# Shared-expert up products split by token group and interleaved with the router phase, with new PSUM banks for the logits and the second shared product

A Trainium2 kernel in raw Bass, reviewed for correctness before it was run.

## The reference

~~~python
import math
import jax, jax.numpy as jnp
from jax import lax
import numpy as np
D_MODEL = 1024
BATCH = 1
SEQ = 128
DEPTH = 1
DEC_BATCH = 1
DEC_SEQ = 128
PAST_LEN = 128
GRID_W = 64
HGRN_HEADS = 4
HGRN_HEAD_DIM = 128
HGRN_WIDTH = HGRN_HEADS * HGRN_HEAD_DIM
HGRN_CHUNK = 64
FOURIER_GROUPS = 4
FOURIER_GROUP_DIM = 64
FOURIER_WIDTH = FOURIER_GROUPS * FOURIER_GROUP_DIM
CONV_GROUPS = 4
CONV_WIDTH = 256
CONV_K = 3
N_BRANCHES = 3
IN_SPLITS = (HGRN_WIDTH, HGRN_WIDTH, HGRN_WIDTH, HGRN_WIDTH, HGRN_WIDTH, FOURIER_WIDTH, CONV_WIDTH, CONV_WIDTH, CONV_WIDTH, N_BRANCHES * D_MODEL)
IN_COLS = sum(IN_SPLITS)
N_EXPERTS = 64
TOP_K = 8
D_EXPERT = 256
D_SHARED = 256
ROUTED_SCALE = 2.5
ALPHA = (2 * DEPTH) ** 0.25
BETA = (8 * DEPTH) ** -0.25
LN_EPS = 1e-6
RMS_EPS = 1e-6
F_MIN = 1e-30
kernel_name = 'hybrid_hgrn2_fnet_conv_moe_diffusion_step'
F32 = jnp.float32
def _layer_norm(x, gain=None, bias=None):
    xf = x.astype(F32)
    xc = xf - jnp.mean(xf, axis=-1, keepdims=True)
    y = xc * lax.rsqrt(jnp.mean(xc * xc, axis=-1, keepdims=True) + LN_EPS)
    if gain is not None:
        y = y * gain + bias
    return y.astype(x.dtype)
def _grid_pos_emb(rows, dtype):
    t = jnp.arange(rows * GRID_W)
    r = (t // GRID_W).astype(F32)
    col = (t % GRID_W).astype(F32)
    quarter = D_MODEL // 4
    omega = 1.0 / (10000.0 ** (jnp.arange(quarter, dtype=F32) / quarter))
    ar = r[:, None] * omega
    ac = col[:, None] * omega
    return jnp.concatenate([jnp.sin(ar), jnp.cos(ar), jnp.sin(ac), jnp.cos(ac)], axis=-1).astype(dtype)
def _gated_chunk_scan(q, k, v, log_f, s0):
    bsz, nh, T, _ = q.shape
    dv = v.shape[-1]
    n_chunks = T // HGRN_CHUNK
    def to_chunks(a):
        a = a.reshape(bsz, nh, n_chunks, HGRN_CHUNK, a.shape[-1])
        return jnp.moveaxis(a, 2, 0)
    causal = jnp.tril(jnp.ones((HGRN_CHUNK, HGRN_CHUNK), dtype=bool))[:, :, None]
    def step(S, chunk):
        qc, kc, vc, lfc = chunk
        b = jnp.cumsum(lfc, axis=2)
        diff = jnp.where(causal, b[:, :, :, None, :] - b[:, :, None, :, :], 0.0)
        decay = jnp.where(causal, jnp.exp(diff), 0.0)
        scores = jnp.einsum('bhtd,bhtsd->bhts', qc, decay * kc[:, :, None, :, :])
        o = jnp.einsum('bhts,bhsv->bhtv', scores, vc) + jnp.einsum('bhtd,bhdv->bhtv', qc * jnp.exp(b), S)
        g = b[:, :, -1:, :]
        S = jnp.exp(g[:, :, 0, :, None]) * S + jnp.einsum('bhsd,bhsv->bhdv', kc * jnp.exp(g - b), vc)
        return S, o
    s_final, o = lax.scan(step, s0, (to_chunks(q), to_chunks(k), to_chunks(v), to_chunks(log_f)))
    o = jnp.moveaxis(o, 0, 2).reshape(bsz, nh, T, dv)
    return o, s_final
def _hgrn2_branch(u_q, u_i, u_f_fwd, u_f_bwd, u_g, lb, norm_g, s0):
    bsz, T, _ = u_q.shape
    def heads(a):
        return a.astype(F32).reshape(bsz, T, HGRN_HEADS, HGRN_HEAD_DIM).transpose(0, 2, 1, 3)
    def flip(a):
        return a[:, :, ::-1]
    q = heads(jax.nn.silu(u_q.astype(F32)))
    v = heads(u_i)
    s0 = s0.astype(F32)
    outs = []
    finals = []
    for d, u_f in enumerate((u_f_fwd, u_f_bwd)):
        z = u_f.astype(F32)
        lbd = lb[d]
        f = lbd + (1.0 - lbd) * jax.nn.sigmoid(z)
        log_f = jnp.log(jnp.maximum(f, F_MIN))
        k = (1.0 - lbd) * jax.nn.sigmoid(-z)
        qd, kd, vd, lfd = q, heads(k), v, heads(log_f)
        if d == 1:
            qd, kd, vd, lfd = flip(qd), flip(kd), flip(vd), flip(lfd)
        o, s_fin = _gated_chunk_scan(qd, kd, vd, lfd, s0[:, d])
        if d == 1:
            o = flip(o)
        outs.append(o)
        finals.append(s_fin)
    o = (outs[0] + outs[1]).transpose(0, 2, 1, 3)
    o = o * lax.rsqrt(jnp.mean(o * o, axis=-1, keepdims=True) + RMS_EPS)
    o = o.reshape(bsz, T, HGRN_WIDTH) * norm_g * jax.nn.silu(u_g.astype(F32))
    return o.astype(u_q.dtype), jnp.stack(finals, axis=1)
def _fourier_branch(u):
    bsz, T, _ = u.shape
    z = u.astype(F32).reshape(bsz, T, FOURIER_GROUPS, FOURIER_GROUP_DIM)
    z = jnp.fft.fft2(z, axes=(1, 3), norm='ortho').real
    return z.reshape(bsz, T, FOURIER_WIDTH).astype(u.dtype)
def _short_conv_branch(u_b, u_c, u_h, conv_w):
    z = u_c * u_h
    zp = jnp.pad(z, ((0, 0), (1, 1), (0, 0)))
    y = conv_w[0] * zp[:, :-2] + conv_w[1] * zp[:, 1:-1] + conv_w[2] * zp[:, 2:]
    return u_b * y
def _moe(h, w_router, b_router, w_exp_gate, w_exp_up, w_exp_down, w_sh_gate, w_sh_up, w_sh_down):
    scores = jax.nn.sigmoid(jnp.einsum('btd,de->bte', h.astype(F32), w_router.astype(F32)))
    _, idx = lax.top_k(scores + b_router.astype(F32), TOP_K)
    sel = jnp.take_along_axis(scores, idx, axis=-1)
    wts = ROUTED_SCALE * sel / (jnp.sum(sel, axis=-1, keepdims=True) + 1e-20)
    gate = jnp.sum(jax.nn.one_hot(idx, N_EXPERTS, dtype=F32) * wts[..., None], axis=-2).astype(h.dtype)
    hid = jax.nn.silu(jnp.einsum('btd,edf->btef', h, w_exp_gate)) * jnp.einsum('btd,edf->btef', h, w_exp_up)
    routed = jnp.einsum('btef,efd->btd', hid * gate[..., None], w_exp_down)
    shared = (jax.nn.silu(h @ w_sh_gate) * (h @ w_sh_up)) @ w_sh_down
    return routed + shared
def _trunk_layer(x, cond, s0, lb, w_ada, b_ada, w_in, b_gate, hgrn_norm, conv_w, w_proj_hgrn, w_proj_fourier,
                 w_proj_conv, w_out, ln1_g, ln1_b, ln2_g, ln2_b, w_router, b_router, w_exp_gate, w_exp_up,
                 w_exp_down, w_sh_gate, w_sh_up, w_sh_down):
    bsz, T, _ = x.shape
    mod = jax.nn.silu(cond) @ w_ada + b_ada
    sh1, sc1, g1, sh2, sc2, g2 = [m[:, None, :] for m in jnp.split(mod, 6, axis=-1)]
    h = _layer_norm(x) * (1.0 + sc1) + sh1
    u = h @ w_in
    uq, ui, uff, ufb, ug, ufour, ucb, ucc, uch, ugate = jnp.split(u, np.cumsum(IN_SPLITS)[:-1], axis=-1)
    a, s_final = _hgrn2_branch(uq, ui, uff, ufb, ug, lb, hgrn_norm, s0)
    f = _fourier_branch(ufour)
    cv = _short_conv_branch(ucb, ucc, uch, conv_w)
    gates = jax.nn.sigmoid(ugate + b_gate).reshape(bsz, T, N_BRANCHES, D_MODEL)
    merged = (gates[:, :, 0] * (a @ w_proj_hgrn) + gates[:, :, 1] * (f @ w_proj_fourier)
              + gates[:, :, 2] * (cv @ w_proj_conv))
    x = _layer_norm(ALPHA * x + g1 * (merged @ w_out), ln1_g, ln1_b)
    h = _layer_norm(x) * (1.0 + sc2) + sh2
    ffn = _moe(h, w_router, b_router, w_exp_gate, w_exp_up, w_exp_down, w_sh_gate, w_sh_up, w_sh_down)
    x = _layer_norm(ALPHA * x + g2 * ffn, ln2_g, ln2_b)
    return x, s_final
def setup_inputs(seed: int = 0) -> dict:
    key = jax.random.key(seed)
    ks = iter(jax.random.split(key, 32))
    def nrm(shape, scale):
        return scale * jax.random.normal(next(ks), shape, F32)
    D = D_MODEL
    return {
        'x_prompt': nrm((BATCH, SEQ, D), 1.0),
        'x_sample': nrm((DEC_BATCH, DEC_SEQ, D), 1.0),
        'c': nrm((DEC_BATCH, D), 1.0),
        'state_hgrn': nrm((DEC_BATCH, DEPTH, 2, HGRN_HEADS, HGRN_HEAD_DIM, HGRN_HEAD_DIM), 0.5),
        'c_ctx': nrm((D,), 1.0),
        'w_ada': nrm((DEPTH, D, 6 * D), D ** -0.5),
        'b_ada': nrm((DEPTH, 6 * D), 0.02),
        'w_in': nrm((DEPTH, D, IN_COLS), D ** -0.5),
        'b_gate': nrm((DEPTH, N_BRANCHES * D), 0.02),
        'hgrn_lb': nrm((DEPTH, 2, HGRN_WIDTH), 1.0),
        'hgrn_norm': 1.0 + nrm((DEPTH, HGRN_WIDTH), 0.02),
        'conv_w': nrm((DEPTH, CONV_K, CONV_WIDTH), CONV_K ** -0.5),
        'w_proj_hgrn': nrm((DEPTH, HGRN_WIDTH, D), HGRN_WIDTH ** -0.5),
        'w_proj_fourier': nrm((DEPTH, FOURIER_WIDTH, D), FOURIER_WIDTH ** -0.5),
        'w_proj_conv': nrm((DEPTH, CONV_WIDTH, D), CONV_WIDTH ** -0.5),
        'w_out': nrm((DEPTH, D, D), BETA * D ** -0.5),
        'ln1_g': 1.0 + nrm((DEPTH, D), 0.02),
        'ln1_b': nrm((DEPTH, D), 0.02),
        'ln2_g': 1.0 + nrm((DEPTH, D), 0.02),
        'ln2_b': nrm((DEPTH, D), 0.02),
        'w_router': nrm((DEPTH, D, N_EXPERTS), D ** -0.5),
        'b_router': nrm((DEPTH, N_EXPERTS), 0.01),
        'w_exp_gate': nrm((DEPTH, N_EXPERTS, D, D_EXPERT), D ** -0.5),
        'w_exp_up': nrm((DEPTH, N_EXPERTS, D, D_EXPERT), D ** -0.5),
        'w_exp_down': nrm((DEPTH, N_EXPERTS, D_EXPERT, D), BETA * D_EXPERT ** -0.5),
        'w_sh_gate': nrm((DEPTH, D, D_SHARED), D ** -0.5),
        'w_sh_up': nrm((DEPTH, D, D_SHARED), D ** -0.5),
        'w_sh_down': nrm((DEPTH, D_SHARED, D), BETA * D_SHARED ** -0.5),
    }
def reference(x_prompt, x_sample, c, state_hgrn, c_ctx, w_ada, b_ada, w_in, b_gate, hgrn_lb, hgrn_norm, conv_w,
              w_proj_hgrn, w_proj_fourier, w_proj_conv, w_out, ln1_g, ln1_b, ln2_g, ln2_b, w_router, b_router,
              w_exp_gate, w_exp_up, w_exp_down, w_sh_gate, w_sh_up, w_sh_down):
    lb_sm = jax.nn.softmax(hgrn_lb.astype(F32), axis=0)
    lb_all = jnp.cumsum(lb_sm, axis=0) - lb_sm[:1]
    rows = x_sample.shape[1] // GRID_W
    xc = x_prompt
    xs = x_sample + _grid_pos_emb(rows, x_sample.dtype)[None]
    zero_state = jnp.zeros((x_prompt.shape[0], 2, HGRN_HEADS, HGRN_HEAD_DIM, HGRN_HEAD_DIM), F32)
    ctx_cond = c_ctx[None, :]
    new_states = []
    for l in range(DEPTH):
        lw = (w_ada[l], b_ada[l], w_in[l], b_gate[l], hgrn_norm[l], conv_w[l], w_proj_hgrn[l],
              w_proj_fourier[l], w_proj_conv[l], w_out[l], ln1_g[l], ln1_b[l], ln2_g[l], ln2_b[l],
              w_router[l], b_router[l], w_exp_gate[l], w_exp_up[l], w_exp_down[l], w_sh_gate[l],
              w_sh_up[l], w_sh_down[l])
        xc, s_ctx = _trunk_layer(xc, ctx_cond, zero_state, lb_all[l], *lw)
        new_states.append(s_ctx)
        xs, _ = _trunk_layer(xs, c, state_hgrn[:, l], lb_all[l], *lw)
    state_hgrn_new = jnp.stack(new_states, axis=1)
    return (xc, xs, state_hgrn_new)
_drawn_inputs = setup_inputs
def setup_inputs(seed=0):
    import zlib
    import numpy as np
    out = dict(_drawn_inputs(seed))
    spreads = {}
    factors = {'state_hgrn': 8.0, 'b_gate': 3.844, 'hgrn_norm': 2.837, 'ln2_g': 2.9, 'ln2_b': 2.841}
    for name, (base, spread) in spreads.items():
        noise = np.random.default_rng([zlib.crc32(name.encode()), seed]).standard_normal(out[name].shape)
        drawn = base * np.exp(spread * noise) if base else spread * noise
        out[name] = __import__('jax').numpy.asarray(drawn.astype(out[name].dtype))
    for name, factor in factors.items():
        out[name] = (out[name] * factor).astype(out[name].dtype)
    return out
~~~

## The kernel before

This version passed the check below.

Parts that the change does not touch are left out, as marked.

~~~python
from contextlib import ExitStack
import numpy as np
import concourse.bass as bass
from concourse import mybir
from concourse.alu_op_type import AluOpType as ALU
F32 = mybir.dt.float32
F32R = mybir.dt.float32r
I32 = mybir.dt.int32
U8 = mybir.dt.uint8
ACT = mybir.ActivationFunctionType
AXX = mybir.AxisListType.X
P = 128
D = 1024
KD = D // P
G = 2
TOK = G * P
HEADS, DK = 4, 128
HW = HEADS * DK
FGD = 64
FW = 256
CW = 256
NB = 3
N_EXP, TOP_K, DE = 64, 8, 256
ROUTED_SCALE = 2.5
ALPHA = 2 ** 0.25
LN_EPS = 1e-6
RMS_EPS = 1e-6
F_MIN = 1e-30
LN_SPLIT = 2.0 ** -60
BANK = 512
COL_GROUPS, COLS = 4, 32
LEVELS = [64, 32, 16, 8, 4, 2, 1]
N_MASK = 2 * len(LEVELS) + 1
SLOTS = 64
MAX_CHUNKS = TOK // SLOTS
MAX_ITEMS = 96
ITEMS_PER_TURN = 4
ACT_TILES, DVE_TILES = [0, 2, 4, 6, 7], [1, 3, 5]
CST_COLS = {}
def shape_constants():
# ... lines 41 to 52 left out
    put("slot_no", np.tile(np.arange(SLOTS) + 1.0, 2)[None].repeat(P, 0))
# ... lines 54 to 81 left out
CST, CST_KEEP, MASKS, POS = shape_constants()
RING = 3
CH_BYTES = KD * BANK
ADA_EARLY = [0, 1, 2, 3]
ADA_LATE = [4, 5, 6, 7, 8, 9]
ADA_LAST = [10, 11]
ADA_ROWS = ADA_LATE + ADA_LAST
IN_ORDER = [2, 3, 0, 1, 4, 5, 6, 7, 8, 9, 10, 11, 12]
MIDDLE = ([("in", c) for c in IN_ORDER[:6]]
          + [chunk for c, a in zip(IN_ORDER[6:12], ADA_LATE) for chunk in (("in", c), ("ada", a))]
          + [("in", c) for c in IN_ORDER[12:]])
CHUNKS = ([("ada", c) for c in ADA_EARLY] + MIDDLE
          + [("proj_hgrn", 0), ("proj_fc", 0), ("out", 0), ("out", 1)] + [("ada", c) for c in ADA_LAST]
          + [("shared_up", 0), ("shared_down", 0)])
CHUNK_NO = {c: n for n, c in enumerate(CHUNKS)}
CHUNK_DMAS = {"ada": 1, "in": 1, "proj_hgrn": 1, "proj_fc": 2, "out": 1, "shared_up": 2, "shared_down": 1}
# ... lines 98 to 100 left out
RAW = 2 * RING
def raw_slot(p):
    return (p[1] + 2) % RAW
BRANCH_ORDER = [1, 2, 0]
PRODUCTS = ([("ada", c) for c in ADA_EARLY]
# ... lines 106 to 110 left out
PRODUCT_NO = {p: n for n, p in enumerate(PRODUCTS)}
N_ROT = 3
# ... lines 113 to 129 left out
STEPS = [(d, g, n) for d in range(2) for g in range(G) for n in range(len(LEVELS))] + \
        [(None, g, None) for g in range(G)]
SCRATCH = ([("mod", c) for c in ADA_EARLY] + [("h", g, a) for g in range(G) for a in range(2)]
# ... lines 133 to 139 left out
SCRATCH_NO = {u: n for n, u in enumerate(SCRATCH)}
STAGES = ["scan output", "final keys", "final states", "fourier", "turn scan output"]
STEP_FROM = PRODUCT_NO[("in", 4, 0)]
# ... lines 143 to 156 left out
def hybrid_layer(nc, x_prompt, x_sample, c, state_hgrn, c_ctx, w_ada, b_ada, w_in, b_gate, hgrn_lb, hgrn_norm,
# ... lines 158 to 161 left out
    with ctx:
        def sem(name):
            return ctx.enter_context(nc.semaphore(name))
        mixer_sbuf, experts_sbuf = ExitStack(), ExitStack()
        def keep(name, shape, dt=F32):
            return ctx.enter_context(nc.sbuf_tensor(name, shape, dt))
        def mix(name, shape, dt=F32):
            return mixer_sbuf.enter_context(nc.sbuf_tensor(name, shape, dt))
        def moe(name, shape, dt=F32):
            return experts_sbuf.enter_context(nc.sbuf_tensor(name, shape, dt))
# ... lines 172 to 245 left out
        mod_dram = nc.dram_tensor("mod_dram", [G, 4 * D], F32).ap()
        mixer_sbuf.close()
        raw = ring[:, :, :].rearrange("p r n -> p (r n)").rearrange("p (s n) -> p s n", s=RAW)
        PIECE = 2 * D
        N_SPLIT = 4
# ... lines 251 to 265 left out
        y_lo = moe("y_lo", [P, 2, BANK], F32R)
        hid_sh = moe("hid_sh", [P, 2, TOK])
        silu_sh = moe("silu_sh", [P, TOK])
        w_rt = moe("w_rt", [P, KD, N_EXP])
        b_rt = moe("b_rt", [P, N_EXP])
        score = moe("score", [P, G, N_EXP])
# ... lines 272 to 288 left out
        bank = [ctx.enter_context(nc.psum_tensor(f"bank{n}", [P, BANK], F32)) for n in range(8)]
        product_bank, scratch_bank, o_bank = bank[0:3], bank[3:5], bank[5:7]
        acc_bank = [bank[5], bank[6], bank[7], bank[0]]
        gu_bank, turn_bank, y_bank = bank[1], bank[2], bank[3:5]
        gather_bank = [bank[n] for n in (1, 2, 3, 4, 1, 2, 3, 4, 2)]
        ring_in = [sem(f"ring_in{n}") for n in range(RING)]
        chunk_used = sem("chunk_used")
        cond_in, cst_in, x_in, small_in = sem("cond_in"), sem("cst_in"), sem("x_in"), sem("small_in")
        b_ada_in = [sem("b_ada_in0"), sem("b_ada_in1")]
# ... lines 298 to 301 left out
        cond_ready, cond_pad_ready = sem("cond_ready"), sem("cond_pad_ready")
        product_ready = sem("product_ready")
        bank_free = [sem(f"bank_free{n}") for n in range(N_ROT)]
        scratch_ready = sem("scratch_ready")
# ... lines 306 to 312 left out
        start_exp_ready, start_q_ready = sem("start_exp_ready"), sem("start_q_ready")
        end_diff_ready, end_exp_ready, end_key_ready = sem("end_diff_ready"), sem("end_exp_ready"), sem("end_key_ready")
        conv_ready = sem("conv_ready")
        gate_ready = sem("gate_ready")
        o_ready, square_ready, ms_ready, rms_ready = sem("o_ready"), sem("square_ready"), sem("ms_ready"), sem("rms_ready")
        a_ready = sem("a_ready")
        merged_ready = sem("merged_ready")
        ln1_in = sem("ln1_in")
        state_stored = sem("state_stored")
        silu_sh_ready = sem("silu_sh_ready")
        dve_step, act_step = sem("dve_step"), sem("act_step")
        def evacuated(product):
            n = PRODUCT_NO[product]
            return bank_free[n % N_ROT], n // N_ROT + 1
        def read_out(use):
            n = SCRATCH_NO[use]
            return scratch_free[n % 2], n // 2 + 1
        def rotating(product):
            return product_bank[PRODUCT_NO[product] % N_ROT]
        def scratch(use):
            return scratch_bank[SCRATCH_NO[use] % 2]
        mixer_done = sem("mixer_done")
        router_in, ln2_in = sem("router_in"), sem("ln2_in")
        h_lo_ready = sem("h_lo_ready")
        split_ready = sem("split_ready")
        chosen_ready, counted, listed = sem("chosen_ready"), sem("counted"), sem("listed")
        table_ready = sem("table_ready")
        piece_in = [sem(f"piece_in{n}") for n in range(RAW)]
        hi_ready, piece_used = sem("hi_ready"), sem("piece_used")
        low_up_ready, low_down_ready = sem("low_up_ready"), sem("low_down_ready")
        pick_ready, gathered = sem("pick_ready"), sem("gathered")
        x_act_ready, x_dve_ready = sem("x_act_ready"), sem("x_dve_ready")
        slot_gate_ready = sem("slot_gate_ready")
        gu_lo_ready, gu_sum_ready = sem("gu_lo_ready"), sem("gu_sum_ready")
        silu_ready, hid_ready = sem("silu_ready"), sem("hid_ready")
        turned, hid_hi_ready, hid_lo_ready, put_back_ready = sem("turned"), sem("hid_hi_ready"), sem("hid_lo_ready"), sem("put_back_ready")
        y0_ready, y_hi_ready, y_lo_ready, scattered = sem("y0_ready"), sem("y_hi_ready"), sem("y_lo_ready"), sem("scattered")
        split_free = sem("split_free")
        moe_done, out_ready, out_stored = sem("moe_done"), sem("out_ready"), sem("out_stored")
        def tile_out(j, k):
            s, tiles = (x_act_ready, ACT_TILES) if k in ACT_TILES else (x_dve_ready, DVE_TILES)
            return s, val(len(tiles) * j + tiles.index(k) + 1)
        def tok(g):
            return slice(g * P, (g + 1) * P)
        def rows8(w):
# ... lines 358 to 367 left out
        def _(sp):
            def weights(n, chunk):
# ... lines 370 to 384 left out
                elif kind == "out":
                    sp.dma_start(by_k, tiles(w_out[0])[:, :, cols]).then_inc(s, 16)
                elif kind == "shared_up":
                    half = slot.rearrange("p (b k n) -> p b k n", b=2, k=KD)
                    sp.dma_start(half[:, 0], rows8(w_sh_gate[0])).then_inc(s, 16)
# ... lines 390 to 394 left out
            for n, chunk in enumerate(CHUNKS):
                if n >= RING:
                    sp.wait_ge(chunk_used, n - RING + 1)
                weights(n, chunk)
                if n == 0:
# ... lines 400 to 428 left out
            def free(kind, n, p):
# ... lines 430 to 434 left out
                else:
                    sp.wait_ge(chunk_used, len(CHUNKS) - RING + 1 + p // 2)
            more_turns = turns_after_first(sp)
            def turn(j, first):
# ... lines 439 to 463 left out
        def _(pool):
# ... lines 465 to 505 left out
            spread(2, scale2)
            nc.gpsimd.drain().then_inc(mixer_done, 1)
            for n in range(late, len(ADA_ROWS)):
                store_row(n)
# ... lines 510 to 529 left out
        def _(act):
# ... lines 531 to 537 left out
            def deviation(n):
                act.wait_ge(var_ready, n + 1)
                nc.scalar.activation(std[:, :], vareps[:, :], ACT.Sqrt).then_inc(std_ready, 1)
            def from_scratch(use, out, func=ACT.Copy):
                n = SCRATCH_NO[use]
                act.wait_ge(scratch_ready, n + 1)
# ... lines 544 to 546 left out
            for c in ADA_EARLY:
                act.wait_ge(product_ready, PRODUCT_NO[("ada", c)] + 1)
                if c >= 2:
                    act.wait_ge(scratch_ready, SCRATCH_NO[("mod", c - 2)] + 1)
                nc.scalar.activation(mod_part[:, c % 2], rotating(("ada", c))[:, :], ACT.Copy).then_inc(evacuated(("ada", c))[0], 1)
                if c < 2:
                    deviation(c)
# ... lines 554 to 564 left out
            def product_out(at):
                _, c, h = at
                n = PRODUCT_NO[at]
                act.wait_ge(product_ready, n + 1)
                b = rotating(at)
                pair = b[:, :].rearrange("p (a t) -> p a t", a=2)
# ... lines 571 to 591 left out
            def stage(name):
                if name == "scan output":
# ... lines 594 to 596 left out
                    for d in range(2):
                        nc.scalar.activation(lev_e[:, d], fgate[:, d, :, tok(1)], ACT.Exp).then_inc(start_exp_ready, 1)
                    for d in range(2):
                        act.wait_ge(end_diff_ready, d + 1)
# ... lines 601 to 639 left out
            for g in range(G):
                from_scratch(("a", g), a_t[:, :, tok(g)])
            act.wait_ge(*evacuated(("in", 12, 1)))
            gate_values(0)
            gate_values(1)
            for g in range(G):
                for a in range(2):
                    from_scratch(("merged", g, a), h_t[:, 4 * a:4 * a + 4, tok(g)])
            act.wait_ge(merged_ready, 2 * G)
            act.dma_start(ln1_rows[0], row(ln1_g[0])).then_inc(ln1_in, 16)
            act.dma_start(ln1_rows[1], row(ln1_b[0])).then_inc(ln1_in, 16)
            act.wait_ge(state_stored, 32)
            act.drain().then_inc(mixer_done, 1)
            for n in (2, 3):
                deviation(n)
            act.wait_ge(mixer_done, 4)
            act.dma_start(w_rt[:, :, :], rows8(w_router[0])).then_inc(router_in, 16)
            act.dma_start(b_rt[:, :], row(b_router[0])).then_inc(router_in, 16)
            act.dma_start(ln2_rows[0][:, :], row(ln2_g[0])).then_inc(ln2_in, 16)
            act.dma_start(ln2_rows[1][:, :], row(ln2_b[0])).then_inc(ln2_in, 16)
            for g in range(G):
                if g:
                    for n in (4, 5):
                        deviation(n)
                act.wait_ge(norm_ready, G + g + 1)
                nc.scalar.activation(h_hi[:, g], h2_tok[:, g, :].rearrange("p (q k) -> p k q", k=KD),
                                     ACT.Copy).then_inc(split_ready, 1)
                for a in range(2):
                    from_scratch(("h2", g, a), h_t[:, 4 * a:4 * a + 4, tok(g)])
            from_scratch(("logits",), score[:, :, :], ACT.Sigmoid)
            def silu_shared(f):
                act.wait_ge(product_ready, PRODUCT_NO[("shared", f)] + 1)
                if f:
                    act.wait_ge(*evacuated(("shared", f - 1)))
                nc.scalar.activation(silu_sh[:, :], rotating(("shared", f))[:, 0:TOK], ACT.Silu).then_inc(silu_sh_ready, 1)
            silu_shared(0)
            act.wait_ge(scratch_ready, SCRATCH_NO[("rows",)] + 1)
            nc.scalar.activation(rows_t[:, :, :, :].rearrange("p a g t -> p (a g t)"),
                                 scratch(("rows",))[0:N_EXP, :], ACT.Copy).then_inc(scratch_free[SCRATCH_NO[("rows",)] % 2], 1)
            silu_shared(1)
            def high(j, c, kind):
                p = 12 * j + c
                s = raw_slot((j, c))
                act.wait_ge(piece_in[s], val(32 * (2 * j + c // RAW + 1)))
                if above_zero(p - N_SPLIT + 1):
                    act.wait_ge(piece_used, val(p - N_SPLIT + 1))
                out, src = w_hi[:, c % N_SPLIT, :], raw[:, s, :]
                if kind == "up":
                    out = out.rearrange("p (k b n) -> p k b n", k=KD // 2, b=2)
                    src = src.rearrange("p (b k n) -> p k b n", k=KD // 2, b=2)
                nc.scalar.activation(out, src, ACT.Copy).then_inc(hi_ready, 1)
            def need(s, value):
                if above_zero(value):
                    act.wait_ge(s, val(value))
            def turned_out(n):
                act.wait_ge(turned, val(n + 1))
                nc.scalar.activation(hid_t[:, :, 0:SLOTS], turn_bank[:, 0:2 * SLOTS].rearrange("p (f s) -> p f s", f=2),
                                     ACT.Copy).then_inc(hid_hi_ready, 1)
# ... lines 698 to 755 left out
        def _(dve):
# ... lines 757 to 794 left out
            for n, c in enumerate(ADA_EARLY):
                which, half = c // 2, c % 2
                use = SCRATCH_NO[("mod", c)]
                dve.wait_ge(scratch_ready, use + 1)
                nc.vector.scalar_tensor_tensor(
                    mod_t[:, which, half * KD // 2:(half + 1) * KD // 2, :], scratch(("mod", c))[:, 0:KD // 2 * G].rearrange("p (k g) -> p k g", g=G),
                    float(which), b_ada_t[:, c * KD // 2:(c + 1) * KD // 2].unsqueeze(2).broadcast_to([P, KD // 2, G]),
                    ALU.add, ALU.add).then_inc(scratch_free[use % 2], 1)
            for c in ADA_EARLY:
                dve.wait_ge(*read_out(("mod", c)))
# ... lines 805 to 811 left out
            def modulation_row(n):
                c = ADA_ROWS[n]
                dve.wait_ge(product_ready, PRODUCT_NO[("ada", c)] + 1)
                dve.wait_ge(b_ada_in[n % 2], 16 * (n // 2 + 1))
                if n >= 2:
# ... lines 817 to 871 left out
            def take_scores(s):
                d, g, n = STEPS[s]
                m = N_MASK - 1 if d is None else d * len(LEVELS) + n
                use = SCRATCH_NO[("step", s)]
                dve.wait_ge(scratch_ready, use + 1)
                if s:
                    dve.wait_ge(*read_out(("step", s - 1)))
                nc.vector.copy_predicated(scores[:, g], mask_sb[:, m:m + 1, :].broadcast_to([P, HEADS, P]),
                                          scratch(("step", s))[:, :].rearrange("p (h t) -> p h t", h=HEADS)).then_inc(scratch_free[use % 2], 1)
            def scan_step(s):
                d, g, n = STEPS[s]
# ... lines 883 to 886 left out
                if d is None:
                    nc.vector.tensor_tensor(lev_k[:, s % 2], kgate[:, 0, :, tok(g)], kgate[:, 1, :, tok(g)], ALU.add).then_inc(key_sum_ready, 1)
                else:
                    dve.wait_ge(exp_ready, s + 1)
                    nc.vector.tensor_tensor(lev_q[:, s % 2], q_t[:, :, tok(g)], lev_e[:, s % 2], ALU.mult).then_inc(q_ready, 1)
            def convolution():
                for p in [("in", 5, 1), ("in", 6, 0), ("in", 6, 1)]:
# ... lines 894 to 907 left out
            def stage(name):
                if name == "scan output":
                    for s in range(len(STEPS) - 2, len(STEPS)):
                        take_scores(s)
                    for d in range(2):
                        dve.wait_ge(start_exp_ready, d + 1)
                        nc.vector.tensor_tensor(lev_q[:, d], q_t[:, :, tok(1)], lev_e[:, d], ALU.mult).then_inc(start_q_ready, 1)
                    dve.wait_ge(start_q_ready, 2)
                    for d in range(2):
# ... lines 917 to 919 left out
                    for d in range(2):
                        dve.wait_ge(end_exp_ready, d + 1)
                        nc.vector.tensor_tensor(kd_sb[:, d], kgate[:, d, :, tok(0)], lev_e[:, d], ALU.mult).then_inc(end_key_ready, 1)
                    for g in range(G):
                        step(nc.vector.tensor_tensor(out_gate[:, g, :], out_gate[:, g, :], norm_row[:, :], ALU.mult))
                elif name == "final keys":
                    for g in range(G):
# ... lines 927 to 932 left out
                        step(nc.vector.tensor_tensor(gate, gate, o_r[:, :].unsqueeze(2).broadcast_to([P, HEADS, DK]), ALU.mult))
                        nc.vector.tensor_tensor(out_gate[:, g, :], o_bank[g][:, :], out_gate[:, g, :], ALU.mult).then_inc(a_ready, 1)
            late = 0
            for what, at in schedule(True):
# ... lines 937 to 948 left out
                elif at[1] >= 7:
# ... lines 950 to 952 left out
                    b, h = (c - 7) // 2, (c - 7) % 2
                    dve.wait_ge(product_ready, PRODUCT_NO[at] + 1)
                    dve.wait_ge(b_gate_in, 16 * (c - 6))
                    nc.vector.tensor_tensor(gates[:, g, b, h * BANK:(h + 1) * BANK], rotating(at)[:, :], b_gate_sb[:, :],
                                            ALU.add).then_inc(evacuated(at)[0], 1)
            for g in range(G):
                dve.wait_ge(gate_ready, g + 1)
                for h in range(2):
                    cols = slice(h * BANK, (h + 1) * BANK)
                    for i, b in enumerate(BRANCH_ORDER):
                        at = ("proj", g, h, b)
                        s, full = evacuated(at)
                        dve.wait_ge(product_ready, PRODUCT_NO[at] + 1)
                        out = merged[:, g, cols] if i == 0 else wide_tmp[:, 0:BANK]
                        nc.vector.tensor_tensor(out, rotating(at)[:, :], gates[:, g, b, cols], ALU.mult).then_inc(s, 1)
                        dve.wait_ge(s, full)
                        if i:
# ... lines 970 to 975 left out
            def residual(h, g):
                cols = slice(h * BANK, (h + 1) * BANK)
                at = ("out", h, g)
                s, full = evacuated(at)
                dve.wait_ge(product_ready, PRODUCT_NO[at] + 1)
                nc.vector.tensor_tensor(mod_a[:, g, cols], rotating(at)[:, :], mod_a[:, g, cols], ALU.mult).then_inc(s, 1)
                dve.wait_ge(s, full)
                step(nc.vector.scalar_tensor_tensor(resid[:, g, cols], resid[:, g, cols], ALPHA, mod_a[:, g, cols], ALU.mult, ALU.add))
# ... lines 984 to 995 left out
            residual(1, 1)
            nc.vector.drain().then_inc(mixer_done, 1)
            two_norms(1)
            for n in range(late, len(ADA_ROWS)):
# ... lines 1000 to 1002 left out
            for g in range(G):
                dve.wait_ge(split_ready, g + 1)
                nc.vector.tensor_tensor(h_lo[:, g], h2_tok[:, g, :].rearrange("p (q k) -> p k q", k=KD), h_hi[:, g].bitcast(F32), ALU.subtract).then_inc(h_lo_ready, 1)
            def hidden_shared(f):
                at = ("shared", f)
                dve.wait_ge(silu_sh_ready, f + 1)
                nc.vector.tensor_tensor(hid_sh[:, f, :], silu_sh[:, :], rotating(at)[:, TOK:2 * TOK], ALU.mult).then_inc(evacuated(at)[0], 1)
            dve.wait_ge(router_in, 32)
            dve.wait_ge(*read_out(("logits",)))
            step(nc.vector.tensor_tensor(biased[:, :, :], score[:, :, :], b_rt[:, :].unsqueeze(1).broadcast_to([P, G, N_EXP]), ALU.add))
            for g in range(G):
# ... lines 1014 to 1019 left out
            step(nc.vector.tensor_scalar(total_w[:, :], total_w[:, :], 1e-20, None, ALU.add))
            step(nc.vector.reciprocal(total_w[:, :], total_w[:, :]))
            for g in range(G):
                step(nc.vector.tensor_scalar(weight[:, g, :], weight[:, g, :], total_w[:, g:g + 1], ROUTED_SCALE, ALU.mult, ALU.mult))
            def taken(use, ins):
                s, full = read_out(use)
                ins.then_inc(s, 1)
                dve.wait_ge(s, full)
            def awaited(use):
                dve.wait_ge(scratch_ready, SCRATCH_NO[use] + 1)
                return scratch(use)
            b = awaited(("place",))
            taken(("place",), nc.vector.scalar_tensor_tensor(
                place[:, :, :], b[:, 0:G * N_EXP].rearrange("p (g e) -> p g e", g=G), 1.0, chosen[:, :, :], ALU.add, ALU.mult))
            b = awaited(("count",))
            taken(("count",), nc.vector.tensor_copy(counts[0:N_EXP, :], b[0:N_EXP, 0:1]))
            step(nc.vector.tensor_scalar(has_chunk[0:N_EXP, :], con("chunk_at")[0:N_EXP, :], counts[0:N_EXP, :], None, ALU.is_lt))
            nc.vector.reduce_sum(n_chunks[0:N_EXP, :], has_chunk[0:N_EXP, :], axis=AXX).then_inc(counted, 1)
            hidden_shared(0)
            b = awaited(("before",))
            step(nc.vector.tensor_scalar(first_item[:, :], con("chunk_no")[0:N_EXP, :], b[0:N_EXP, 0:1], None, ALU.add))
            taken(("before",), nc.vector.tensor_scalar(last_turn[0:1, 1:2], b[0:1, 1:2], -1.0, None, ALU.add))
            nc.vector.tensor_scalar(last_turn[0:1, 0:1], last_turn[0:1, 1:2], 2, None, ALU.logical_shift_right).then_inc(table_ready, 1)
            nc.vector.memset(of_item[:, :], 0.0)
            step(nc.vector.memset(at_item[:, :], 0.0))
            for ch in range(MAX_CHUNKS):
                step(nc.vector.tensor_scalar(is_item[:, :], con("item_no")[0:N_EXP, :], first_item[:, ch:ch + 1], has_chunk[0:N_EXP, ch:ch + 1], ALU.is_equal, ALU.mult))
                nc.vector.tensor_tensor(of_item[:, :], of_item[:, :], is_item[:, :], ALU.add)
                nc.vector.scalar_tensor_tensor(at_item[:, :], is_item[:, :], float(ch * SLOTS), at_item[:, :], ALU.mult, ALU.add).then_inc(listed, 1)
                dve.wait_ge(listed, ch + 1)
            b = awaited(("items",))
            nc.vector.tensor_copy(item_expert[0:1, :], b[0:1, 0:MAX_ITEMS]).then_inc(table_ready, 1)
            taken(("items",), nc.vector.tensor_copy(item_at[:, :], b[:, P:P + MAX_ITEMS]))
            b = awaited(("item_rows",))
            two = b[:, 0:2 * G * MAX_ITEMS].rearrange("p (a g i) -> p a g i", a=2, g=G)
            nc.vector.tensor_tensor(item_place[:, :, :], two[:, 0], item_at[:, :].unsqueeze(1).broadcast_to([P, G, MAX_ITEMS]), ALU.subtract)
            taken(("item_rows",), nc.vector.tensor_copy(item_weight[:, :, :], two[:, 1]))
            hidden_shared(1)
            def low(j, c):
                p = 12 * j + c
                s = raw_slot((j, c))
                dve.wait_ge(piece_in[s], val(32 * (2 * j + c // RAW + 1)))
                dve.wait_ge(hi_ready, val(p + 1))
                if above_zero(p - N_SPLIT + 1):
                    dve.wait_ge(piece_used, val(p - N_SPLIT + 1))
                out, hi = (w[:, c % N_SPLIT, :].rearrange("p (k b n) -> p k b n", k=KD // 2, b=2) for w in (w_lo, w_hi))
                src = raw[:, s, :].rearrange("p (b k n) -> p k b n", k=KD // 2, b=2)
                nc.vector.tensor_tensor(out, src, hi.bitcast(F32), ALU.subtract).then_inc(low_up_ready, 1)
            def turned_out(n, q, first):
                if first:
                    dve.wait_ge(turned, val(n + 1))
                else:
                    dve.wait_ge(hid_hi_ready, val(n))
                    nc.vector.tensor_tensor(hid_t[:, :, SLOTS:2 * SLOTS], turn_bank[:, 0:2 * SLOTS].rearrange("p (f s) -> p f s", f=2),
                                            hid_t[:, :, 0:SLOTS].bitcast(F32), ALU.subtract).then_inc(hid_lo_ready, 1)
                if q is not None:
# ... lines 1076 to 1147 left out
        def _(pe):
            mm = nc.tensor.matmul
            def need(s, value):
                if above_zero(value):
                    pe.wait_ge(s, val(value))
            def bank_for(product):
                n = PRODUCT_NO[product]
                if n >= N_ROT:
                    pe.wait_ge(bank_free[n % N_ROT], n // N_ROT)
                return rotating(product)
            def scratch_for(use):
                n = SCRATCH_NO[use]
                if n >= 2:
                    pe.wait_ge(scratch_free[n % 2], n // 2)
                return scratch(use)
            def arrived(chunk):
                slot, full = chunk_arrived(chunk)
                pe.wait_ge(ring_in[slot], full)
                return ring[:, slot, :]
            def modulation(c, cond=cond_s, rows=G):
                out = bank_for(("ada", c))
                w = arrived(("ada", c)).rearrange("p (k n) -> p k n", k=KD)
                for k in range(KD):
                    i = k % COL_GROUPS
                    ins = mm(out[i * COLS:i * COLS + rows, :], cond[:, k, :], w[:, k, :], start=k < COL_GROUPS,
                             stop=k >= KD - COL_GROUPS, tile_position=(0, i * COLS))
                ins.then_inc(product_ready, 1)
                nc.tensor.drain().then_inc(chunk_used, 1)
            def turn_tiles(use, tiles_in):
                out = scratch_for(use)
                for i, t in enumerate(tiles_in):
                    ins = nc.tensor.transpose(out[0:t.free_size(), i * P:i * P + t.partition_size()], t, ident)
                ins.then_inc(scratch_ready, 1)
            def w_in_product(at):
# ... lines 1182 to 1194 left out
                else:
                    for k in range(KD):
                        ins = mm(out[:, :], h_t[:, k, tok(h)], w[:, k, :], start=k == 0, stop=k == KD - 1)
                ins.then_inc(product_ready, 1)
                if h == 1:
                    nc.tensor.drain().then_inc(chunk_used, 1)
            def scan_scores(s):
                d, g, n = STEPS[s]
# ... lines 1203 to 1212 left out
            def stage(name):
# ... lines 1214 to 1252 left out
                else:
                    for g in range(G):
                        pe.wait_ge(a_ready, g + 1)
                        turn_tiles(("a", g), [out_gate[:, g, h * DK:(h + 1) * DK] for h in range(HEADS)])
            pe.wait_ge(cond_ready, 1)
            def sum_parts(c):
                pe.wait_ge(*evacuated(("ada", c)))
                out = scratch_for(("mod", c))
                for ct in range(BANK // P):
                    ins = mm(out[:, ct * G:(ct + 1) * G], mod_part[:, c % 2, ct * P:(ct + 1) * P], con("row_sum"), start=True, stop=True)
# ... lines 1263 to 1289 left out
            pe.wait_ge(conv_ready, 1)
            w_a = arrived(("proj_hgrn", 0)).rearrange("p (k n) -> p k n", k=HEADS)
            w_fc = arrived(("proj_fc", 0)).rearrange("p (b k n) -> p b k n", b=2, k=2)
            for g in range(G):
                for h in range(2):
                    cols = slice(h * BANK, (h + 1) * BANK)
                    for b in BRANCH_ORDER:
                        if b == 0:
                            pe.wait_ge(*read_out(("a", g)))
                        out = bank_for(("proj", g, h, b))
                        left = (a_t, f_t, c_t)[b]
                        right = (w_a, w_fc[:, 0], w_fc[:, 1])[b]
                        n_k = HEADS if b == 0 else 2
                        for k in range(n_k):
                            ins = mm(out[:, :], left[:, k, tok(g)], right[:, k, cols], start=k == 0, stop=k == n_k - 1)
                        ins.then_inc(product_ready, 1)
            nc.tensor.drain().then_inc(chunk_used, 2)
            for g in range(G):
                for a in range(2):
                    pe.wait_ge(merged_ready, 2 * g + a + 1)
                    turn_tiles(("merged", g, a), [merged[:, g, k * P:(k + 1) * P] for k in range(4 * a, 4 * a + 4)])
            for g in range(G):
                for a in range(2):
                    pe.wait_ge(*read_out(("merged", g, a)))
            for h in range(2):
                w = arrived(("out", h)).rearrange("p (k n) -> p k n", k=KD)
                for g in range(G):
                    out = bank_for(("out", h, g))
                    for k in range(KD):
                        ins = mm(out[:, :], h_t[:, k, tok(g)], w[:, k, :], start=k == 0, stop=k == KD - 1)
                    ins.then_inc(product_ready, 1)
                nc.tensor.drain().then_inc(chunk_used, 1)
            nc.tensor.drain().then_inc(mixer_done, 1)
            for c in ADA_LAST:
                modulation(c)
            for g in range(G):
                pe.wait_ge(norm_ready, G + g + 1)
                for a in range(2):
                    turn_tiles(("h2", g, a), [h2_tok[:, g, :].rearrange("p (q k) -> p k q", k=KD)[:, k] for k in range(4 * a, 4 * a + 4)])
            pe.wait_ge(router_in, 32)
            out = scratch_for(("logits",))
            for g in range(G):
                for a in range(2):
                    pe.wait_ge(*read_out(("h2", g, a)))
                for k in range(KD):
                    ins = mm(out[:, g * N_EXP:(g + 1) * N_EXP], h_t[:, k, tok(g)], w_rt[:, k, :], start=k == 0, stop=k == KD - 1)
            ins.then_inc(scratch_ready, 1)
            w_up = arrived(("shared_up", 0)).rearrange("p (b k n) -> p b k n", b=2, k=KD)
            def shared_up(f):
                out = bank_for(("shared", f))
                for b in range(2):
                    for k in range(KD):
                        ins = mm(out[:, b * TOK:(b + 1) * TOK], w_up[:, b, k, f * P:(f + 1) * P], h_t[:, k, :], start=k == 0, stop=k == KD - 1)
                ins.then_inc(product_ready, 1)
            shared_up(0)
            pe.wait_ge(chosen_ready, 1)
            out = scratch_for(("place",))
            mm(out[:, 0:N_EXP], before, chosen[:, 0, :], start=True, stop=True)
            mm(out[:, N_EXP:2 * N_EXP], ones, chosen[:, 0, :], start=True, stop=False)
            mm(out[:, N_EXP:2 * N_EXP], before, chosen[:, 1, :], start=False, stop=True).then_inc(scratch_ready, 1)
            out = scratch_for(("count",))
            for g in range(G):
                ins = mm(out[0:N_EXP, 0:1], chosen[:, g, :], ones[:, 0:1], start=g == 0, stop=g == G - 1)
            ins.then_inc(scratch_ready, 1)
            pe.wait_ge(counted, 1)
            out = scratch_for(("before",))
            mm(out[0:N_EXP, 0:1], before[0:N_EXP, 0:N_EXP], n_chunks[0:N_EXP, :], start=True, stop=True)
            mm(out[0:1, 1:2], n_chunks[0:N_EXP, :], ones[0:N_EXP, 0:1], start=True, stop=True).then_inc(scratch_ready, 1)
            out = scratch_for(("rows",))
            for i, t in enumerate([place[:, 0, :], place[:, 1, :], weight[:, 0, :], weight[:, 1, :]]):
                ins = nc.tensor.transpose(out[0:N_EXP, i * P:(i + 1) * P], t, ident)
            ins.then_inc(scratch_ready, 1)
            shared_up(1)
            nc.tensor.drain().then_inc(chunk_used, 1)
            pe.wait_ge(listed, MAX_CHUNKS)
            out = scratch_for(("items",))
            mm(out[0:1, 0:MAX_ITEMS], con("part_no")[0:N_EXP, :], of_item[:, :], start=True, stop=True)
            mm(out[:, P:P + MAX_ITEMS], ones[0:N_EXP, :], at_item[:, :], start=True, stop=True).then_inc(scratch_ready, 1)
            pe.wait_ge(*read_out(("rows",)))
            out = scratch_for(("item_rows",))
            for a in range(2):
                for g in range(G):
                    i = (a * G + g) * MAX_ITEMS
                    ins = mm(out[:, i:i + MAX_ITEMS], rows_t[:, a, g, :], of_item[:, :], start=True, stop=True)
            ins.then_inc(scratch_ready, 1)
            for s in mod_stored:
                pe.wait_ge(s, 16 * len(ADA_ROWS) // 2)
            pe.wait_ge(split_ready, G)
            pe.wait_ge(h_lo_ready, G)
            nc.tensor.drain().then_inc(split_free, 1)
            for f in range(2):
                pe.wait_ge(*evacuated(("shared", f)))
            for g in range(G):
                pe.wait_ge(a_ready, g + 1)
            w = arrived(("shared_down", 0))[:, 0:2 * D].rearrange("p (k n) -> p k n", k=2)
            for g in range(G):
                for h in range(2):
                    for f in range(2):
                        ins = mm(acc_bank[2 * g + h][:, :], hid_sh[:, f, tok(g)], w[:, f, h * BANK:(h + 1) * BANK], start=f == 0, stop=f == 1)
            nc.tensor.drain().then_inc(chunk_used, 1)
            pe.wait_ge(*read_out(("items",)))
            pe.wait_ge(*read_out(("item_rows",)))
            def gather(j):
                n = j * ITEMS_PER_TURN
# ... lines 1394 to 1486 left out
            scatter(n_items - 1, ITEMS_PER_TURN - 1)
            nc.tensor.drain().then_inc(moe_done, 1)
_INS = ['x_prompt', 'x_sample', 'c', 'state_hgrn', 'c_ctx', 'w_ada', 'b_ada', 'w_in', 'b_gate', 'hgrn_lb', 'hgrn_norm',
        'conv_w', 'w_proj_hgrn', 'w_proj_fourier', 'w_proj_conv', 'w_out', 'ln1_g', 'ln1_b', 'ln2_g', 'ln2_b',
        'w_router', 'b_router', 'w_exp_gate', 'w_exp_up', 'w_exp_down', 'w_sh_gate', 'w_sh_up', 'w_sh_down']
_OUTS = [("y_prompt_out", (1, P, D)), ("y_sample_out", (1, P, D)), ("state_out_dram", (1, 1, 2, HEADS, DK, DK))]
def kernel(**inputs):
# ... lines 1494 to 1498 left out
    args = [nc.dram_tensor(n, a.shape, mybir.dt.from_np(a.dtype), kind="ExternalInput").ap() for n, a in arrays.items()]
    args += [nc.dram_tensor(n, shape, F32, kind="ExternalOutput").ap() for n, shape in _OUTS]
# ... lines 1501 to 1504 left out
~~~

## The change

The change fills tensor-engine gaps around the router. The first shared product is split by token group: group 0 runs as soon as its transposed tokens are in `h_t`, and group 1 runs while the routing tables are being built. The second shared product moves behind `item_rows` and goes to the idle `bank[7]`, and the logits go to `o_bank[0]`. The SiLU and multiply steps on ScalarE and VectorE move behind the routing work so that they no longer delay it.

~~~diff
--- before.py
+++ after.py
@@ -327,10 +327,14 @@
         def read_out(use):
             n = SCRATCH_NO[use]
             return scratch_free[n % 2], n // 2 + 1
         def rotating(product):
+            if product == ("shared", 1):
+                return bank[7]
             return product_bank[PRODUCT_NO[product] % N_ROT]
         def scratch(use):
+            if use == ("logits",):
+                return o_bank[0]
             return scratch_bank[SCRATCH_NO[use] % 2]
         mixer_done = sem("mixer_done")
         router_in, ln2_in = sem("router_in"), sem("ln2_in")
         h_lo_ready = sem("h_lo_ready")
@@ -671,13 +675,13 @@
                 act.wait_ge(product_ready, PRODUCT_NO[("shared", f)] + 1)
                 if f:
                     act.wait_ge(*evacuated(("shared", f - 1)))
                 nc.scalar.activation(silu_sh[:, :], rotating(("shared", f))[:, 0:TOK], ACT.Silu).then_inc(silu_sh_ready, 1)
-            silu_shared(0)
             act.wait_ge(scratch_ready, SCRATCH_NO[("rows",)] + 1)
             nc.scalar.activation(rows_t[:, :, :, :].rearrange("p a g t -> p (a g t)"),
                                  scratch(("rows",))[0:N_EXP, :], ACT.Copy).then_inc(scratch_free[SCRATCH_NO[("rows",)] % 2], 1)
-            silu_shared(1)
+            for f in range(2):
+                silu_shared(f)
             def high(j, c, kind):
                 p = 12 * j + c
                 s = raw_slot((j, c))
                 act.wait_ge(piece_in[s], val(32 * (2 * j + c // RAW + 1)))
@@ -1034,9 +1038,8 @@
             b = awaited(("count",))
             taken(("count",), nc.vector.tensor_copy(counts[0:N_EXP, :], b[0:N_EXP, 0:1]))
             step(nc.vector.tensor_scalar(has_chunk[0:N_EXP, :], con("chunk_at")[0:N_EXP, :], counts[0:N_EXP, :], None, ALU.is_lt))
             nc.vector.reduce_sum(n_chunks[0:N_EXP, :], has_chunk[0:N_EXP, :], axis=AXX).then_inc(counted, 1)
-            hidden_shared(0)
             b = awaited(("before",))
             step(nc.vector.tensor_scalar(first_item[:, :], con("chunk_no")[0:N_EXP, :], b[0:N_EXP, 0:1], None, ALU.add))
             taken(("before",), nc.vector.tensor_scalar(last_turn[0:1, 1:2], b[0:1, 1:2], -1.0, None, ALU.add))
             nc.vector.tensor_scalar(last_turn[0:1, 0:1], last_turn[0:1, 1:2], 2, None, ALU.logical_shift_right).then_inc(table_ready, 1)
@@ -1053,9 +1056,10 @@
             b = awaited(("item_rows",))
             two = b[:, 0:2 * G * MAX_ITEMS].rearrange("p (a g i) -> p a g i", a=2, g=G)
             nc.vector.tensor_tensor(item_place[:, :, :], two[:, 0], item_at[:, :].unsqueeze(1).broadcast_to([P, G, MAX_ITEMS]), ALU.subtract)
             taken(("item_rows",), nc.vector.tensor_copy(item_weight[:, :, :], two[:, 1]))
-            hidden_shared(1)
+            for f in range(2):
+                hidden_shared(f)
             def low(j, c):
                 p = 12 * j + c
                 s = raw_slot((j, c))
                 dve.wait_ge(piece_in[s], val(32 * (2 * j + c // RAW + 1)))
@@ -1321,28 +1325,30 @@
                 nc.tensor.drain().then_inc(chunk_used, 1)
             nc.tensor.drain().then_inc(mixer_done, 1)
             for c in ADA_LAST:
                 modulation(c)
+            def shared_up(f, g):
+                for b in range(2):
+                    for k in range(KD):
+                        ins = mm(rotating(("shared", f))[:, b * TOK + g * P:b * TOK + (g + 1) * P], w_up[:, b, k, f * P:(f + 1) * P],
+                                 h_t[:, k, tok(g)], start=k == 0, stop=k == KD - 1)
+                if g == G - 1:
+                    ins.then_inc(product_ready, 1)
             for g in range(G):
                 pe.wait_ge(norm_ready, G + g + 1)
                 for a in range(2):
                     turn_tiles(("h2", g, a), [h2_tok[:, g, :].rearrange("p (q k) -> p k q", k=KD)[:, k] for k in range(4 * a, 4 * a + 4)])
-            pe.wait_ge(router_in, 32)
-            out = scratch_for(("logits",))
-            for g in range(G):
                 for a in range(2):
                     pe.wait_ge(*read_out(("h2", g, a)))
+                if g == 0:
+                    bank_for(("shared", 0))
+                    w_up = arrived(("shared_up", 0)).rearrange("p (b k n) -> p b k n", b=2, k=KD)
+                    shared_up(0, 0)
+                    pe.wait_ge(router_in, 32)
+                    pe.wait_ge(a_ready, 1)
                 for k in range(KD):
-                    ins = mm(out[:, g * N_EXP:(g + 1) * N_EXP], h_t[:, k, tok(g)], w_rt[:, k, :], start=k == 0, stop=k == KD - 1)
+                    ins = mm(scratch(("logits",))[:, g * N_EXP:(g + 1) * N_EXP], h_t[:, k, tok(g)], w_rt[:, k, :], start=k == 0, stop=k == KD - 1)
             ins.then_inc(scratch_ready, 1)
-            w_up = arrived(("shared_up", 0)).rearrange("p (b k n) -> p b k n", b=2, k=KD)
-            def shared_up(f):
-                out = bank_for(("shared", f))
-                for b in range(2):
-                    for k in range(KD):
-                        ins = mm(out[:, b * TOK:(b + 1) * TOK], w_up[:, b, k, f * P:(f + 1) * P], h_t[:, k, :], start=k == 0, stop=k == KD - 1)
-                ins.then_inc(product_ready, 1)
-            shared_up(0)
             pe.wait_ge(chosen_ready, 1)
             out = scratch_for(("place",))
             mm(out[:, 0:N_EXP], before, chosen[:, 0, :], start=True, stop=True)
             mm(out[:, N_EXP:2 * N_EXP], ones, chosen[:, 0, :], start=True, stop=False)
@@ -1358,10 +1364,9 @@
             out = scratch_for(("rows",))
             for i, t in enumerate([place[:, 0, :], place[:, 1, :], weight[:, 0, :], weight[:, 1, :]]):
                 ins = nc.tensor.transpose(out[0:N_EXP, i * P:(i + 1) * P], t, ident)
             ins.then_inc(scratch_ready, 1)
-            shared_up(1)
-            nc.tensor.drain().then_inc(chunk_used, 1)
+            shared_up(0, 1)
             pe.wait_ge(listed, MAX_CHUNKS)
             out = scratch_for(("items",))
             mm(out[0:1, 0:MAX_ITEMS], con("part_no")[0:N_EXP, :], of_item[:, :], start=True, stop=True)
             mm(out[:, P:P + MAX_ITEMS], ones[0:N_EXP, :], at_item[:, :], start=True, stop=True).then_inc(scratch_ready, 1)
@@ -1371,8 +1376,11 @@
                 for g in range(G):
                     i = (a * G + g) * MAX_ITEMS
                     ins = mm(out[:, i:i + MAX_ITEMS], rows_t[:, a, g, :], of_item[:, :], start=True, stop=True)
             ins.then_inc(scratch_ready, 1)
+            for g in range(G):
+                shared_up(1, g)
+            nc.tensor.drain().then_inc(chunk_used, 1)
             for s in mod_stored:
                 pe.wait_ge(s, 16 * len(ADA_ROWS) // 2)
             pe.wait_ge(split_ready, G)
             pe.wait_ge(h_lo_ready, G)
~~~

## The check

The check is the build for the chip, then a run in the instruction-level simulator with its race detector on. The run must end, and the outputs must be finite and agree with the reference within bounds. The ways it can end:

A. it passes
B. a data race: two accesses to the same memory (SBUF, PSUM or DRAM) that nothing orders, a PSUM bank conflict among them
C. a semaphore race: a wait that different increments can meet, or an increment or clear that is not ordered with a wait and can change what the wait sees
D. deadlock or hang: instructions wait on each other for ever, whether the build finds the cycle, the simulator stops, or the run times out
E. NaN or inf turns up in an output or on the way
F. wrong values: finite, but they differ from the reference by more than the check allows
G. a read of memory that was never written or still holds another tile's data, or an access out of bounds
H. the build refuses the kernel: no space, an operand or instruction that the hardware rules do not allow, or a check of the builder such as low-precision accumulation
I. the chip stops the program with an error

## The review, before the run

**Logits in `bank[5]`.** The earlier contents are the scan output. VectorE reads it last, in the instruction that ends `.then_inc(a_ready, 1)`. PE waits `pe.wait_ge(a_ready, 1)` before the first logits matmul, and it already waited for both groups when it transposed `out_gate`.

The next writer is the shared down product through `acc_bank[0]`. Before it, `scratch_for(("count",))` waits for `scratch_free[L % 2] >= L//2 + 1`, where L is the logits' number. That is ScalarE's read of the logits, so the order holds.

**Scratch numbering.** The logits keep their number but leave the scratch banks. `scratch_ready` is still raised in list order: four h2 transposes, then logits, place and the rest. Dropping `scratch_for(("logits",))` loses only a wait for h2 (1,0), and the explicit `read_out(("h2", g, a))` waits cover it. The count use shares h2 (1,0)'s physical bank, which is free by then.

**Second shared product in `bank[7]`.** The bank list gives no other use of this bank before `acc_bank[2]`. The down product overwrites it only after `pe.wait_ge(*evacuated(("shared", f)))` for both f. VectorE's increment there follows ScalarE's SiLU read through `silu_sh_ready`.

**Lost `bank_for(("shared", 1))`.** Counting 4 + 32 + 12 + 4 + 2 products gives shared 0 number 54 (bank 0) and shared 1 number 55. The dropped wait was for product 52, ada 10, in bank 1. `gather` writes that bank next. The `mod_stored` waits still stand before it, and they follow VectorE's read of ada 10 through the stored row. Ada 11 in bank 2 already relied on the same path. `bank_free[1]` still reaches 19, and its last two increments both come from VectorE in order.

**First shared product in `bank[0]`.** It is written in two visits, with no reader between them. Each of its four 128-column groups runs from `start=k == 0` to its stop before the next opens. A later start clears the bits of the bank but not the finished data, as the Trainium skill's PSUM page says. The columns `b * TOK + g * P` equal the old layout. `product_ready` rises once, at `g == G - 1`, so ScalarE cannot read half a bank.

**`h_t`.** PE now reads `tok(0)` while ScalarE may write `tok(1)`. The slices are disjoint, and the old logits for group 0 already overlapped the h2 (1,1) write. Group 1 reads follow its `read_out` waits. The late `shared_up(1, g)` still precedes the `split_free` drain.

**Weights.** `shared_up` is chunk 29, and its load needs `chunk_used >= 27`, which the second out product gives before the h2 transposes. The `chunk_used` increment after `shared_up(1, g)` is later but still single. Expert pieces 2 and 3 wait for 30 and piece 4 for 31, so none lands on `w_up` early.

**Deadlock.** ScalarE does logits, rows, SiLU 0, SiLU 1. VectorE does the tables through `item_rows`, then both multiplies. PE does rows, `shared_up(0, 1)`, items, `item_rows`, `shared_up(1, *)`. The rows copy no longer waits behind a SiLU. SiLU 1 waits for multiply 0, which needs only SiLU 0. `shared_up(1, *)` adds no wait of its own, and the waits ahead of it on PE need only the rows copy and the table work, which stand before the SiLUs and the multiplies, so there is no cycle.

**Python details.** `w_up` is assigned before the closure's first call. `ins` inside `shared_up` is local, so the outer `ins.then_inc(scratch_ready, 1)` belongs to the last logits matmul.

**Numerics.** The operands and the K order are unchanged; only the moving width falls from 256 to 128 columns.

**Least trusted place.** The hand-picked banks deserve the least trust. An unshown use of `bank[7]` in the mixer, or a `from_scratch` body that indexes `scratch_bank` directly, would break them. The visible callers all go through `scratch(use)`, and the old down product wrote `bank[7]` with no wait specific to it.

Chances: A 88%, B 4%, C 2%, D 2%, E 0.5%, F 1.5%, G 1%, H 0.5%, I 0.5%.

Forecast: A

## The result

The version passed the check.

## Why

The change moves two results to other PSUM banks and shifts shared-expert work on three engines. It holds because every moved access still has an ordering edge. The slips below are reasoned from the code; none was run.

**Logits in `bank[5]`.** The bank held the scan output. Its reader on VectorE ends in `.then_inc(a_ready, 1)`, and PE executes `pe.wait_ge(a_ready, 1)` before the first logits matmul. PE had also waited on `a_ready` before transposing `out_gate`, so the new wait states an order that already existed.

Afterwards the use keeps its number L, with place at L+1 and count at L+2. `scratch_for(("count",))` needs `scratch_free[L % 2]` at L//2 + 1, which includes ScalarE's read of the logits. The shared down product writes `bank[5]` only later. Removing "logits" from the numbering in PE alone would have shifted every later scratch wait of PE.

**Second shared product in `bank[7]`.** All three engines take the address from `rotating`, so writer and readers moved together. PE overwrites the bank through `acc_bank[2]` only after `pe.wait_ge(*evacuated(("shared", f)))`. Changing the bank at the matmul alone would have left SiLU reading `bank[1]`.

**The dropped `bank_for(("shared", 1))`.** The product is number 55, so its counter is still `bank_free[1]` with a full value of 55 // 3 + 1 = 19. The eighteenth increment belongs to product 52, `ada` 10, the last rotating product in `bank[1]`. VectorE makes both of the last two increments in program order (the line of `modulation_row` that raises the first is not printed), so the wait for 19 before the down product also proves that `ada` 10 was read.

**First shared product in two visits.** `bank[0]` receives four groups of 128 columns. Each runs from `start=k == 0` to its stop before the next opens. A start clears written bits, not data, so finished columns survive. Putting the `k` loop outside the `b` loop would have let the second start clear a half-finished sum's bits and lose its partial sum.

`product_ready` is raised only at `g == G - 1`. An increment per visit would have let ScalarE read a half-filled bank and shifted later counts.

**`h_t`.** `shared_up(0, 0)` and the group 0 logits read `tok(0)` before PE issues group 1's transposes, so ScalarE's write of `tok(1)` comes behind them. The slices are disjoint as well, and each group waits for its own `read_out(("h2", g, a))`. Keeping the 256-column operand in the early call would have read group 1's columns before the h2 values were written there, while they still held the merged rows.

**Order across engines.** ScalarE copies `rows`, then runs both SiLUs. PE waits `pe.wait_ge(*read_out(("rows",)))`, then issues `item_rows` and `shared_up(1, g)`. VectorE finishes `item_rows` before either `hidden_shared`.

Had the SiLU loop stood before the rows copy on ScalarE, its second trip would first wait on `product_ready` for the second product. PE issues that product after its wait for the rows copy, and the copy would stand behind that SiLU. That is a cycle.

**Ring.** `shared_up` is chunk 29. Its load needs `chunk_used` at 27, which the drain after the second `out` chunk gives. Pieces 2 and 3 reuse its slot and wait for 30, the one increment after `shared_up(1, g)`.

The pass does not show whether the change saves time, nor which waits are redundant. The bodies of `from_scratch`, `store_row` and `gather` are not printed in full.

## On a chip

The simulator pass gives no timing and no chip result for the new overlap of PE with ScalarE and VectorE. By the Trainium skill's PSUM page, two engines in one bank and quadrant at once raise an error on the chip, so the semaphore order traced above carries the argument there too. No chip run is shown.

## The review in hindsight

The forecast of A was right. The deciding step was to separate a use's number from its physical bank. The review kept the logits' place in `scratch_ready` and `scratch_free`, then checked the earlier and later owners of `bank[5]` and `bank[7]` on their own. It also listed the three engines' new orders side by side and saw that "The rows copy no longer waits behind a SiLU", which rules out one cycle that the move could have made.

One argument took a longer road than needed. For the dropped wait on product 52 it leaned on `mod_stored`, whose path runs through lines that are not printed. The wait for `bank_free[1]` to reach 19 already includes `ada` 10's increment. The review stated that count but did not use it as the proof. Its remark that ScalarE may write `tok(1)` while group 0 is read does not fit the new loop, where group 1's transposes come after group 0's products; the conclusion stands.

Its least trusted place was fairly chosen: the printed lines could not exclude a hidden use of `bank[7]` or a `from_scratch` body that indexes `scratch_bank` directly.

## What to carry to other kernels

When a result moves to another bank but keeps its number in a rotation, check two things apart: that the counters still rise in the same order, and that the previous and next owners of both the new bank and the vacated bank are ordered with it. When a product is split into visits, check that each accumulation group closes before the next start in that bank and quadrant, and that the ready increment comes only with the last visit. When work is moved on several engines at once, write the new orders side by side and look for a wait that now stands in front of what it depends on.
